# A change to a kernel

A Trainium2 kernel in raw Bass. Each change is traced through the code before it is run; then its result is given, and at the end why.

## The inputs

From the reference program:

~~~python
D_MODEL = 1024
BATCH = 1
SEQ = 256
DEPTH = 2
N_A_LAYERS = (DEPTH + 1) // 2
N_C_LAYERS = DEPTH // 2
D_FF = 4 * D_MODEL
EPS = 1e-6
NEG = -1e30
CONV_WIDTH = D_MODEL // 2
CONV_GROUPS = 8
CONV_K = 3
MLA_HEADS = 8
MLA_NOPE = 64
MLA_ROPE = 32
MLA_V = 64
MLA_KV_RANK = 256
MLA_Q_RANK = 3 * MLA_KV_RANK
ROPE_THETA = 10000.0
MLA_Q_BLOCK = 128
A_IN = 3 * CONV_WIDTH + MLA_Q_RANK + MLA_KV_RANK + MLA_ROPE
A_MIX = CONV_WIDTH + MLA_HEADS * MLA_V
NSA_HEADS = 16
NSA_GROUPS = 4
NSA_REP = NSA_HEADS // NSA_GROUPS
NSA_DH = 64
CMP_LEN = 32
CMP_STRIDE = 16
SLC_LEN = 64
N_SEL = 16
WINDOW = 512
NSA_Q_BLOCK = 32
FORCE_BONUS = 1e4
KV_W = NSA_GROUPS * NSA_DH
C_MIX = NSA_HEADS * NSA_DH
C_IN = C_MIX + 6 * KV_W + 3 * NSA_HEADS
CHUNK = 64
N_META = 16
PAD_FRONT = 128 - N_META
Q_BLOCK = 128
NORM_EPS = 1e-6
NEG_INF = -1e30
A_HEADS = 8
A_DIM = 64
IDX_HEADS = 8
IDX_DIM = 64
IDX_SCALE = (IDX_DIM ** -0.5) * (IDX_HEADS ** -0.5)
TOPK_MAX = 256
B_HEADS = 4
B_DK = 64
B_DV = 128
def setup_inputs(seed=0):
    out = dict(first_inputs(seed))
    for name, value in second_inputs(seed + 1).items():
        if name != "x":
            out[name + "_2"] = value
    return out
def setup_inputs(seed=0):
    import zlib
    import numpy as np
    out = dict(_drawn_inputs(seed))
    spreads = {}
    factors = {'a_q_norm': 6.515,
     'a_kv_norm': 4.178,
     'c_cmp_pe_k': 8.0,
     'rel_bias_2': 8.0,
     'norm_g_2': 3.895,
     'final_g_2': 2.878,
     'gla_gate_b_2': 5.421}
    for name, (base, spread) in spreads.items():
        noise = np.random.default_rng([zlib.crc32(name.encode()), seed]).standard_normal(out[name].shape)
        drawn = base * np.exp(spread * noise) if base else spread * noise
        out[name] = __import__('jax').numpy.asarray(drawn.astype(out[name].dtype))
    for name, factor in factors.items():
        out[name] = (out[name] * factor).astype(out[name].dtype)
    return out
~~~

## The kernel

This version passes the check below. Parts that the changes do not touch are left out, as marked.

~~~python
# ... lines 1 to 4 stand in the diff
F32 = mybir.dt.float32
F32R = mybir.dt.float32r
ALU = mybir.AluOpType
ACT = mybir.ActivationFunctionType
AX = mybir.AxisListType
P = 128
SEQ, D = 256, 1024
KD = D // P
META = 16
TT = SEQ + META
# ... lines 15 to 20 left out
MLA_H, MLA_NOPE, MLA_ROPE, MLA_QD = 8, 64, 32, 96
CONV_W = 512
Q_RANK, KV_RANK = 768, 256
NSA_H, NSA_G, NSA_R, DH = 16, 4, 4, 64
CMP_LEN, CMP_STRIDE = 32, 16
N_CMP = (SEQ - CMP_LEN) // CMP_STRIDE + 1
# ... lines 27 to 30 left out
GLA_H, DK, DV = 4, 64, 128
CHUNK = 64
SB_H = 8
N_CH = 1 + SEQ // CHUNK
CH_AT = [0] + [META + CHUNK * c for c in range(SEQ // CHUNK)]
CH_N = [META] + [CHUNK] * (SEQ // CHUNK)
TOK2 = [(0, META), (META, P), (META + P, P)]
CHUNK_TILES = 16
RING = 4
# ... lines 40 to 45 stand in the diff
        tiles.append((name, lead, list(rows), list(cols)))
    def align(n):
        while len(tiles) % n:
            tiles.append(None)
    def feature_major(name, lead, col_sets, rows=None, n_rows=None):
        rows = list(range(n_rows)) if rows is None else rows
        for cols in col_sets:
            for k in range(0, len(rows), P):
                tile(name, lead, rows[k:k + P], cols)
# ... lines 55 to 59 left out
    def spans(start, n):
        return [range(start + P * i, start + P * i + P) for i in range(n)]
    def mlp(layer):
        align(HALF)
        def up(j):
            for m in range(FF_STEP):
                feature_major("mlp_w1", layer, spans(P * (FF_STEP * j + m), 1), n_rows=D)
        def down(j):
            for m in range(KD):
                feature_major("mlp_w2", layer, spans(P * m, 1),
                              rows=list(range(P * FF_STEP * j, P * FF_STEP * (j + 1))))
        up(0)
        for j in range(FF_STEPS - 1):
            up(j + 1)
            down(j)
        down(FF_STEPS - 1)
# ... lines 76 to 79 left out
    feature_major("a_w_in", 0, spans(CONV_W, 4) + spans(2 * CONV_W, 4) + spans(0, 4), n_rows=D)
    feature_major("a_w_q_up", 0, [range(MLA_QD * h, MLA_QD * h + MLA_QD) for h in range(MLA_H)], n_rows=Q_RANK)
    feature_major("a_w_kv_up", 0, [[P * h + i for h in (2 * j, 2 * j + 1) for i in range(64)]
                                   for j in range(4)], n_rows=KV_RANK)
# ... lines 84 to 101 stand in the diff
    feature_major("w_in_ab_2", 0, [range(4168, 4184)], n_rows=D)
    feature_major("w_in_ab_2", 0, spans(2632, 4), n_rows=D)
    token_major("w_in_ab_2", 0, list(range(3144, 3656)), D)
    feature_major("w_in_ab_2", 0, spans(0, 4) + spans(512, 4), n_rows=D)
# ... lines 106 to 111 stand in the diff
    token_major("w_in_cd_2", 0, list(range(2560, 3072)), D)
    feature_major("w_in_cd_2", 0, spans(1024, 4) + spans(3072, 4), n_rows=D)
    feature_major("w_out_cd_2", 0, spans(0, 8), n_rows=D)
    align(CHUNK_TILES)
# ... lines 116 to 129 left out
PARAMS = {}
def param_plan():
    at = 0
# ... lines 133 to 143 left out
        at, n = PARAMS[name]
# ... lines 145 to 170 left out
    half = MLA_ROPE // 2
# ... lines 172 to 178 left out
    src = i.copy()
# ... lines 180 to 185 left out
    centre, end = start + (CMP_LEN - 1) / 2.0, start + CMP_LEN - 1
# ... lines 187 to 247 left out
    at, places = 0, {}
# ... lines 249 to 255 left out
        at, n = places[name]
        out[:a.shape[0], at:at + n] = a
    return out
class Mark:
    def __init__(self, sem, value, per=0, i=None):
        self.sem, self.value, self.per, self.i = sem, value, per, i
    def earlier(self, rounds=1):
        return Mark(self.sem, self.value - rounds * self.per, self.per, self.i)
class Counter:
    def __init__(self, sem):
        self.sem, self.n, self.per, self.i = sem, 0, 0, None
    def mark(self, ins, step=1):
        ins.then_inc(self.sem, step)
        self.n += step
        return Mark(self.sem, self.n, self.per, self.i)
# ... lines 271 to 276 left out
class Engine(Counter):
    def __init__(self, eng, sem):
        super().__init__(sem)
        self.eng, self.known = eng, {}
    def after(self, *marks):
        for m in marks:
            if m is None:
                continue
            if isinstance(m, (list, tuple)):
                self.after(*m)
            elif m.per:
                self.eng.wait_ge(m.sem, m.i * m.per + m.value)
            elif self.known.get(m.sem.name, 0) < m.value:
                self.eng.wait_ge(m.sem, m.value)
                self.known[m.sem.name] = m.value
def build(nc, weights, params_d, const_d, const2_d, x_d, out_d, by_distance_d, places, places2, tiles):
    n_chunks = weights.shape[0]
    with ExitStack() as ctx:
        def sb(name, shape, where=ctx, dtype=F32):
            return where.enter_context(nc.sbuf_tensor(name, shape, dtype))
        def sem(name):
            return ctx.enter_context(nc.semaphore(name))
        PE = Engine(nc.tensor, sem("pe_done"))
        V = Engine(nc.vector, sem("dve_done"))
        A = Engine(nc.scalar, sem("act_done"))
        G = Engine(nc.gpsimd, sem("pool_done"))
        SP = Engine(nc.sync, sem("sp_done"))
        freed = Counter(sem("half_freed"))
        split = Counter(sem("half_split"))
        arrived = [sem(f"chunk_arrived_{s}") for s in range(RING)]
        counters = (PE, V, A, G, freed)
        psum = ctx.enter_context(nc.psum_tensor("psum", [P, 8 * 512], F32))
        def bank(b, n=1):
            return psum[:, 512 * b:512 * (b + n)]
# ... lines 311 to 319 left out
        xT = sb("residual", [P, KD, TT])
        h_high = sb("operand_high", [P, KD, TT], dtype=F32R)
        h_low = sb("operand_low", [P, KD, TT], dtype=F32R)
        sq = sb("squares", [P, KD, TT])
        mT = sb("branch_out", [P, KD, TT])
# ... lines 325 to 330 stand in the diff
                return ident_s[:, :]
            at, n = places[name]
            return con[:, at:at + n]
        def C2(name):
            at, n = places2[name]
            return held["constants_2"][:, at:at + n]
        def param(name):
            at, n = PARAMS[name]
            return par[:, at:at + n]
        def stream_weights():
# ... lines 341 to 345 left out
            with nc.sync.Fori(0, full - 1) as r:
                for s in range(RING):
                    nc.sync.wait_ge(split.sem, r * (2 * RING) + 2 * (s + 1))
                    src = weights[bass.ds(r * RING + (RING + s), 1), :, :].rearrange("a p n -> (a p) n")
                    nc.sync.dma_start(ring[:, s, :], src).then_inc(arrived[s], 16)
            for c in range(full * RING, n_chunks):
                nc.sync.wait_ge(split.sem, 2 * (c - RING + 1))
                nc.sync.dma_start(ring[:, c % RING, :], weights[c]).then_inc(arrived[c % RING], 16)
        def split_into(high, low, src, waits, lower=None):
            A.after(waits)
# ... lines 356 to 359 left out
        class Stream:
# ... lines 361 to 363 left out
            def split_next(self):
# ... lines 365 to 371 left out
                A.after(Mark(arrived[s], 16 * (chunk // RING + 1), per * 16 * ROUND_HALVES // (2 * RING), self.round),
                        Mark(freed.sem, n - SPLITS + 1, per * ROUND_HALVES, self.round) if n >= SPLITS else None)
                V.after(A.mark(nc.scalar.copy(w_high[:, place, :], raw)))
                split.mark(nc.vector.tensor_tensor(w_low[:, place, :], raw, w_high[:, place, :].bitcast(F32), ALU.subtract))
            def take(self, n=1):
# ... lines 377 to 381 left out
                if self.round is None:
                    PE.after(Mark(split.sem, half + 1))
                elif t == 0:
                    PE.after(Mark(split.sem, half + 1, ROUND_HALVES, self.round))
# ... lines 386 to 399 left out
        W = Stream()
# ... lines 401 to 405 left out
        def all_wait():
            marks = [Mark(c.sem, c.n) for c in counters if c.n]
            for e in (PE, V, A, G):
                e.after(marks)
        def product(out, rhs, waits=(), ready=None):
            PE.after(waits)
# ... lines 412 to 419 left out
        class Banks:
            def __init__(self, ids):
                self.ids, self.n, self.read = list(ids), 0, {}
            def take(self, n=1):
                b = self.ids[self.n % len(self.ids)]
                self.n += n
                return b, [self.read.get(b + i) for i in range(n)]
            def readers(self, b, marks):
                self.read[b] = marks
        def project(n_tiles, rhs, width, banks, evacuate, waits=(), cols=P, ready=None):
            per_bank = 512 // width
            marks = []
            for m0 in range(0, n_tiles, per_bank):
                n = min(per_bank, n_tiles - m0)
                b, free = banks.take()
                for m in range(n):
                    done = product(bank(b)[:, m * width:(m + 1) * width], rhs, (waits, free), ready)
                view = bank(b)[0:cols, 0:n * width].rearrange("p (m n) -> p m n", m=n)
                read = evacuate(m0, n, view, done)
                banks.readers(b, read)
                marks.append(read)
            return marks
        def project_tokens(n_k, lhs, out_tiles, n_cols, waits=()):
            PE.after(waits)
            per = (n_cols + P - 1) // P
            for k in range(n_k):
                w = W.take(per)
                for out, first in out_tiles:
                    ins = multiply(out, [part[:, first:first + P] for part in lhs(k)], [part[:, 0:n_cols] for part in w],
# ... lines 449 to 465 left out
        def add_stats(sums, squares, first, last):
# ... lines 467 to 473 stand in the diff
            return PE.mark(add_stats(sums, sq[:, k, toks], k == 0, k == KD - 2))
        def pre_norm(gain, toks, x_marks, b=6, split_it=True, squared=None, stats=None):
            x_marks = list(x_marks) if isinstance(x_marks, (list, tuple)) and len(x_marks) == KD else [x_marks] * KD
            w = toks.stop - toks.start
            if stats is None:
                for k in range(0, KD, 2):
                    ready = square_pair(k, xT[:, k:k + 2, toks], toks, (x_marks[k], x_marks[k + 1]))
                    stats = pair_stats(k, bank(b)[:, 0:w], toks, ready)
            rstd = mT[:, 0, toks]
            if squared is not None:
                squared()
            V.after(inverse_root(bank(b)[:, 0:w], D, rstd, mT[:, 1, toks], stats), x_marks)
            marks, low = [], None
            for k in range(KD):
                v = V.mark(nc.vector.scalar_tensor_tensor(sq[:, k, toks], xT[:, k, toks], gain[:, k:k + 1],
                                                          rstd, ALU.mult, ALU.mult))
                if not split_it:
                    marks.append(v)
                    continue
                if low is not None:
                    marks.append(low())
                A.after(v)
                a = A.mark(nc.scalar.copy(h_high[:, k, toks], sq[:, k, toks]))
                def low(k=k, a=a, e=G if k % 2 else V):
                    e.after(a)
                    return e.mark(e.eng.tensor_tensor(h_low[:, k, toks], sq[:, k, toks], h_high[:, k, toks].bitcast(F32), ALU.subtract))
            if split_it:
                marks.append(low())
            return marks
        def operand(tiles_, toks):
            return [(h_high[:, k, toks], h_low[:, k, toks]) for k in tiles_]
        def keep_branch(pair, src, gain, done):
            s = square_pair(2 * pair, src.rearrange("p (m n) -> p m n", m=2), X1, done)
            for m in (2 * pair, 2 * pair + 1):
                v = V.mark(nc.vector.tensor_scalar(mT[:, m, X1], src[:, (m % 2) * SEQ:(m % 2 + 1) * SEQ], gain[:, m:m + 1], None, ALU.mult))
# ... lines 509 to 518 stand in the diff
                G.after(t)
# ... lines 520 to 527 stand in the diff
                for m in range(2):
                    done = product(bank(o)[:, m * SEQ:(m + 1) * SEQ], y_tiles, (waits, free))
                if squared is not None:
# ... lines 531 to 537 stand in the diff
                turn[0] += 1
                if turn[0] % 2:
                    V.after(done)
                    return V.mark(nc.vector.tensor_copy(dst(m0, n), view))
# ... lines 542 to 554 stand in the diff
                    for pair in range(2):
                        b = 2 * half + pair
                        for m in range(2):
                            done = product(bank(b)[:, m * SEQ:(m + 1) * SEQ], operand(range(KD), X1), ready=ready)
# ... lines 559 to 566 left out
                def down(half, made, each_bank=None):
                    PE.after(made)
                    for m in range(KD):
                        out = bank(4 + m // 2)[:, (m % 2) * SEQ:(m % 2 + 1) * SEQ]
                        for k in range(FF_STEP):
                            ins = multiply(out, W.take(), (hid_high[:, half, k, :], hid_low[:, half, k, :]), False, False)
# ... lines 573 to 585 left out
                with nc.Fori(0, rounds, engines=(mybir.EngineType.PE, mybir.EngineType.Activation,
# ... lines 587 to 590 left out
                    read1, made1 = up(1, Mark(V.sem, vec - 5, per_vec, i), Mark(freed.sem, used, ROUND_HALVES, i))
                    down0 = down(0, Mark(V.sem, vec, per_vec, i))
                    read0, made0 = up(0, Mark(V.sem, vec - 1, per_vec, i), down0)
# ... lines 594 to 599 left out
                all_made, all_down = Mark(V.sem, V.n), Mark(freed.sem, freed.n)
                read1, made1 = up(1, all_made, all_down)
                down(0, all_made)
                squares = []
                def result(pair, done):
                    if squares:
                        branch_stats(pair - 1, squares[-1], 0)
# ... lines 607 to 615 stand in the diff
            scores_b, turned_b = Banks((0, 1)), Banks((2, 3))
            raw, prob, turned, stat = bufs
            state = {}
            prob_free, raw_free, turned_free = [None] * PROBS, [None] * RAWS, [None] * TURNED
            PE.after(waits)
# ... lines 621 to 689 left out
        s_in = [sem(f"loaded_{i}") for i in range(6)]
        def load(n, dst, src):
            nc.scalar.dma_start(dst, src).then_inc(s_in[n], 16)
# ... lines 693 to 700 left out
        set_ones = G.mark(nc.gpsimd.memset(ones[:, :], 1.0))
        G.mark(nc.gpsimd.memset(zero_one[:, 0:1], 0.0))
        set_eps = G.mark(nc.gpsimd.memset(zero_one[:, 1:2], EPS))
# ... lines 704 to 709 stand in the diff
            nc.sync.dma_start(out_d, xT[:, :, toks]).then_inc(s_out, 16)
            nc.sync.wait_ge(s_out, 16)
        with ExitStack() as own:
# ... lines 713 to 719 left out
            qT = sb("a_q", [P, MLA_H, SEQ], own)
# ... lines 721 to 723 left out
            raw = sb("a_raw", [P, RAWS, 3 * P], own)
            prob = sb("a_prob", [P, PROBS, 3 * P], own)
# ... lines 726 to 734 stand in the diff
            e_kv = project(2, hk, SEQ, pb, copy_alternating(lambda m, n: kvn[:, m:m + n, :]))
            e_kr = project(1, hk, SEQ, pb, copy_alternating(lambda m, n: kr[64:96, None, :]), cols=MLA_ROPE)
            for e in (PE, A, V, G):
                e.after(have_par, have_con)
            S1 = slice(0, SEQ)
            def inner_norm(src, k0, n_t, gain, waits, width):
                A.after(waits)
                V.after(waits)
                s = A.mark(nc.scalar.activation(sq[:, 0:n_t, S1], src[:, :, :], ACT.Square))
                PE.after(s)
                for k in range(n_t):
                    ins = add_stats(bank(6)[:, 0:SEQ], sq[:, k, S1], k == 0, k == n_t - 1)
                rstd = mT[:, 0, S1]
                V.after(inverse_root(bank(6)[:, 0:SEQ], width, rstd, mT[:, 1, S1], PE.mark(ins)))
                marks = []
# ... lines 750 to 828 left out
            cur = {}
            def head_out(u):
# ... lines 831 to 833 left out
                half = slice(64 * (u % 2), 64 * (u % 2) + 64)
# ... lines 835 to 839 left out
                return bank(b)[half, 0:SEQ], True, True, cur["free"], (evacuate if u % 2 else None)
            y_conv = [split_into(h_high[:, k, X1], h_low[:, k, X1], yc[:, k, :], e_yc) for k in range(4)]
            causal_units(MLA_H, (raw, prob, turned, stat), (C("causal"), None), float(MLA_QD) ** -0.5,
                         lambda u: qT[0:MLA_QD, u, :], lambda u: kT[0:MLA_QD, u, :],
# ... lines 844 to 851 stand in the diff
            hid = sb("c_hidden", [64, 2, NSA_G * N_CMP], own)
            gel = sb("c_gelu", [64, 2, NSA_G * N_CMP], own)
            hv4 = sb("c_hidden_v", [64, NSA_G, NSA_R, CMP_PAD], own)
            kcz = sb("c_kc", [P, 2, NSA_G, N_CMP], own)
            vcb = sb("c_vc", [P, NSA_G, NSA_R, DH], own)
            kz = sb("c_k", [P, 2, 2, NSA_G, SEQ], own)
            val = sb("c_v", [P, 2, 2 * NSA_G * DH], own)
            gates = sb("c_gates", [P, 2, 3 * NSA_H], own)
            qT = sb("c_q", [P, KD, SEQ], own)
# ... lines 861 to 865 left out
            prob = sb("c_prob", [P, PROBS, 3 * P], own)
            turned = sb("c_turned", [P, TURNED, 3 * P], own)
# ... lines 868 to 874 stand in the diff
                V.after(done)
                dst = zT[:, m0 // 2].rearrange("p (m h) t -> p m h t", h=2)
                V.mark(nc.vector.tensor_copy(dst[:, :, 0, :], view[0:64]))
                return V.mark(nc.vector.tensor_copy(dst[:, :, 1, :], view[64:128]))
            e_z = project(4, hk, SEQ, pb, split_groups, ready=n)
            V.after(e_z, have_par)
            for j, pe in enumerate(("pe_k", "pe_v")):
                for half in range(2):
# ... lines 883 to 888 stand in the diff
                PE.after(free)
                w = W.take(8)
                for l in range(16):
                    for part in w:
                        ins = nc.tensor.matmul(bank(b)[0:64, 0:NSA_G * N_CMP], part[:, DH * l:DH * l + DH].bitcast(F32),
# ... lines 894 to 910 left out
            t = V.mark(nc.vector.tensor_scalar(gel[:], gel[:], 0.5, None, ALU.mult))
            V.after(t, zeroed)
# ... lines 913 to 928 stand in the diff
            A.after(done)
            A.mark(nc.scalar.copy(val[:, 0, :], bank(b0)))
# ... lines 931 to 952 left out
            src = bank(b)[0:64, 0:60].rearrange("p (g n) -> p g n", g=NSA_G)
# ... lines 954 to 958 left out
            for g in range(NSA_G):
                ins = nc.tensor.matmul(bank(b)[:, DH * g:DH * g + DH], hv4[:, g].rearrange("p r n -> p (r n)"), param("w2_v")[0:64],
# ... lines 961 to 963 left out
            for r in range(NSA_R):
                rows = slice(CMP_PAD * r, CMP_PAD * r + CMP_PAD)
                e_vc = V.mark(nc.vector.tensor_copy(vcb[rows, :, r, :], bank(b)[rows, 0:NSA_G * DH].rearrange("p (g d) -> p g d", g=NSA_G)))
            pb.readers(b, e_vc)
# ... lines 968 to 976 stand in the diff
            by_head = cs[:, :, :, :].rearrange("p t h n -> p (t h) n")
            tops = cst[:, :, :].rearrange("p t h -> p (t h)")
            spread_tops = tops[:, :, None].to_broadcast([P, 2 * NSA_H, N_CMP])
# ... lines 980 to 998 left out
            def turn_blocks():
                PE.after(e_pc)
                for t in range(2):
                    for g in range(NSA_G):
                        ins = nc.tensor.transpose(bank(6 + t)[:, P * g:P * g + P], pc[:, t, NSA_R * g:NSA_R * g + NSA_R, :].rearrange("p h n -> p (h n)"), C("ident"))
# ... lines 1004 to 1008 left out
            def head_out(u):
# ... lines 1010 to 1020 left out
                odd = (u // 2) % 2
# ... lines 1022 to 1032 left out
            causal_units(2 * NSA_H, (raw, prob, turned, stat), (C("distance"), lambda u: slope[u // 2]), None,
                         lambda u: qT[:, u // 4, :], lambda u: kz[:, u % 2, (u // 2) % 2, group(u), :], values,
                         lambda u: gates[:, :, NSA_H * (1 + u % 2) + u // 2], head_out, ())
        A.after([Mark(c.sem, c.n) for c in counters])
# ... lines 1037 to 1048 stand in the diff
        def evacuate_one(eng, out):
            def evacuate(m0, n, view, done):
                eng.after(done)
                if eng is A:
# ... lines 1053 to 1062 left out
        def tokens_by_chunk(dst, waits, banks):
            bs = [banks.take() for _ in TOK2]
            done = project_tokens(KD, lambda k: hk[k], [(bank(b), q0) for (b, _), (q0, nq) in zip(bs, TOK2)],
                                  512, [waits] + [f for _, f in bs])
# ... lines 1067 to 1074 left out
        def tokens_by_tile(dst, waits, banks):
            bs = [banks.take() for _ in TOK2]
            done = project_tokens(KD, lambda k: hk[k], [(bank(b), q0) for (b, _), (q0, nq) in zip(bs, TOK2)],
                                  512, [waits] + [f for _, f in bs])
# ... lines 1079 to 1084 left out
        def linear_attention(kind, qz, kt, kd, vals, turned_k, att, states, decay, mask, zeta, inter, oT, banks, waits, first_query):
# ... lines 1086 to 1119 left out
            for c in range(N_CH - 1):
# ... lines 1121 to 1123 left out
                for h in range(GLA_H):
                    half = 64 * (h % 2)
                    ins = nc.tensor.matmul(bank(b)[half:half + 64, DV * (h // 2):DV * (h // 2) + DV], turned_k[0:n, c, DK * h:DK * h + DK],
# ... lines 1127 to 1139 left out
            for h in range(GLA_H):
                b, free = banks.take()
                PE.after(free, list(att_mark.values()), state)
                for c in range(first_query, N_CH):
                    cols, n = slice(CH_AT[c], CH_AT[c] + CH_N[c]), CH_N[c]
                    ins = nc.tensor.matmul(bank(b)[:, cols], vals[0:n, c, DV * h:DV * h + DV], att[0:n, c, h, 0:n], start=True, stop=(c == 0))
                    if c > 0:
                        ins = nc.tensor.matmul(bank(b)[:, cols], states[:, c, h // 2], inter(h, cols), start=False, stop=True)
                done = PE.mark(ins)
                A.after(done)
                toks = slice(CH_AT[first_query], TT)
                e = A.mark(nc.scalar.copy(oT[:, h, toks], bank(b)[:, toks]))
# ... lines 1152 to 1160 stand in the diff
                    PE.after(free, ready[h])
                    done = PE.mark(nc.tensor.matmul(bank(b)[:, 0:w], ones[:, :], oT[:, h, toks], start=True, stop=True))
# ... lines 1163 to 1168 stand in the diff
                PE.after(A.mark(nc.scalar.activation(rstd, oT[:, h, toks], ACT.Square)))
                b, free = banks.take()
                PE.after(free)
                done = PE.mark(add_stats(bank(b)[:, 0:w], rstd, True, True))
                y = inverse_root(bank(b)[:, 0:w], DV, rstd, yT[:, t_tile + h, toks], done)
# ... lines 1174 to 1180 stand in the diff
                k = y_tile + h
                v = V.mark(nc.vector.scalar_tensor_tensor(yT[:, k, toks], oT[:, h, toks], 0.5, gate[:, h, :], ALU.mult, ALU.mult))
                last = split_into(h_high[:, k, toks], h_low[:, k, toks], yT[:, k, toks], v, G if h % 2 else V)
            return last
        with ExitStack() as own:
# ... lines 1186 to 1189 left out
            gb = sb("b_gate_b", [P, 4, TT], own)
# ... lines 1191 to 1196 left out
            relu_s = sb("b_relu", [P, 2, K2], own)
            top8 = sb("b_top8", [P, 2, 8], own)
# ... lines 1199 to 1205 stand in the diff
                V.after(done, zeroed)
                V.mark(nc.vector.tensor_copy(ikz[0:64, 0, :], view[:, 0, :]))
                return V.mark(nc.vector.tensor_copy(ikz[64:128, 1, :], view[:, 0, :]))
            e_ik = project(1, hk, TT, pb, both_halves, cols=64)
# ... lines 1210 to 1226 left out
            s_dist = sem("by_distance_written")
# ... lines 1228 to 1268 left out
            with ExitStack() as gla:
# ... lines 1270 to 1327 left out
                def gla_decay(j, c):
                    last = CH_AT[c] + CH_N[c] - 1
                    return [(slice(0, P), e1[:, j, last:last + 1])]
                marks = linear_attention("gla", lambda h, cols: qz[:, h, cols], kt, kd, vb, turned_k, att, states, gla_decay,
                                         lambda n: C2("within")[0:n, None, 0:n].to_broadcast([n, GLA_H, n]), None,
                                         lambda h, cols: qz[:, h, cols], oT, pb, None, 0)
                gla_through = [Mark(c.sem, c.n) for c in counters]
            with ExitStack() as att_own:
                bias = sb("d_bias", [P, DSA_H, BIAS_W], att_own)
                s_bias = sem("bias_loaded")
                G.after(gla_through, Mark(s_dist, 16))
# ... lines 1339 to 1345 stand in the diff
                        V.after(done)
                        V.mark(nc.vector.tensor_copy(dst[0:64, 2 * m0, :], view[0:64, 0, :]))
# ... lines 1348 to 1353 left out
                PE.after(Mark(s_dist, 16))
                e_gb = project(4, hk, TT, pb, twice_silu(lambda m: gb[:, m, :]))
                nc.scalar.preload_act_table_set("natural_log_exp_and_others")
                for _ in W.background:
# ... lines 1358 to 1364 stand in the diff
                t12 = sb("d_turned", [P, 2, 3 * P], att_own)
                t0 = sb("d_turned_meta", [META, 2, TT], att_own)
# ... lines 1367 to 1376 left out
                state, cur = {}, {}
                def scores(h):
# ... lines 1379 to 1381 left out
                    for c0, c1, sc, t, rows in parts:
                        q0 = TOK2[t][0]
                        ins = nc.tensor.matmul(bank(b)[0:rows, c0:c1], aq[:, h // 2, q0:q0 + rows], akz[:, h, 0:c1 - c0], start=True, stop=False)
                        sh = BIAS_SHIFT[t]
                        ins = nc.tensor.matmul(bank(b)[0:rows, c0:c1], C2("flip")[:, 0:rows], bias[:, h, sh:sh + c1 - c0], start=False, stop=True)
# ... lines 1387 to 1433 left out
                def weigh(h):
# ... lines 1435 to 1438 left out
                    b, half, vc = cur["b"], slice(64 * (h % 2), 64 * (h % 2) + 64), slice(64 * h, 64 * h + 64)
# ... lines 1440 to 1444 left out
                    if h % 2:
                        V.after(done)
                        v = V.mark(nc.vector.scalar_tensor_tensor(yT[:, h // 2, :], bank(b)[:, 0:TT], 0.5, ga[:, h // 2, :], ALU.mult, ALU.mult))
                        out_b.readers(b, v)
                        k = h // 2
# ... lines 1450 to 1455 stand in the diff
            made, late, stats = [], [], []
            def add_to_residual(m0, n, view, done):
                V.after(done)
                v = V.mark(nc.vector.tensor_tensor(xT[:, m0, :], view[:, 0, :], xT[:, m0, :], ALU.add))
                made.append(v)
                if m0 % 2:
                    if late:
                        k, ready = late.pop()
                        stats.append(pair_stats(k, bank(6)[:, 0:TT], T2, ready))
                    late.append((m0 - 1, square_pair(m0 - 1, xT[:, m0 - 1:m0 + 1, :], T2, made[-2:])))
                return v
            ab_through = [Mark(c.sem, c.n) for c in counters]
            PE.after(e_yb, cur["last"])
# ... lines 1469 to 1474 stand in the diff
            dqz = sb("e_dq", [P, SB_H, SEQ], own)
            dk = sb("e_dk", [P, 4, TT], own)
            dv = sb("e_dv", [P, 3, 512], own)
            G.after(ab_through)
            zeroed = G.mark(nc.gpsimd.memset(dqz[:], 0.0))
            n = pre_norm(param("norm_g")[:, 8:16], T2, x_done, stats=stats)
            all_wait()
            hk, hq = operand(range(KD), T2), operand(range(KD), X1)
            pb = Banks(range(8))
            with ExitStack() as ret:
# ... lines 1485 to 1489 left out
                xq = sb("r_q_xi", [P, GLA_H, TT], ret)
# ... lines 1491 to 1494 left out
                oT = sq[:, 0:GLA_H]
# ... lines 1496 to 1529 left out
                def ret_decay(j, c):
                    return [(slice(64 * half, 64 * half + 64), float(gamma[2 * j + half] ** CHUNK)) for half in range(2)]
                def zeta(c):
                    at = GLA_H * (0 if c == 0 else 1)
                    return C2("zeta")[0:CH_N[c], at:at + GLA_H]
# ... lines 1535 to 1541 stand in the diff
                        rows = slice(64 * half, 64 * half + 64)
                        dst = dqz[rows, 2 * m0:2 * m0 + 2 * n, :].rearrange("p (m h) t -> p m h t", h=2)[:, :, half, :]
# ... lines 1544 to 1548 left out
                def twice_silu_wide(dst):
# ... lines 1550 to 1552 left out
                        V.after(t)
                        return V.mark(nc.vector.scalar_tensor_tensor(dst[:, m0:m0 + n, :], dst[:, m0:m0 + n, :], 1.0, view, ALU.add, ALU.mult))
# ... lines 1555 to 1563 stand in the diff
                wt = sb("s_weights", [P, 3, 3 * P], st)
                ab0 = sb("s_abs_meta", [META, 3, SEQ], st)
                lg0 = sb("s_log_meta", [META, 3, SEQ], st)
                wt0 = sb("s_weights_meta", [META, 3, SEQ], st)
                minus = sb("s_minus_ones", [P, P], st)
                nc.scalar.preload_act_table_set("natural_log_exp_and_others")
                m1 = G.mark(nc.gpsimd.memset(minus[:], -1.0))
                PE.after(m1)
                zb, zb0, out_b = Banks((0, 1)), Banks((2, 3)), Banks((6, 7))
                sum_free, sum0_free = [None], [None]
                state, cur = {}, {}
# ... lines 1575 to 1628 left out
                def weigh(h):
# ... lines 1630 to 1640 left out
                    if h % 2:
                        V.after(done)
                        v = V.mark(nc.vector.scalar_tensor_tensor(yT[:, 4 + h // 2, X1], bank(cur["b"])[:, 0:SEQ], 0.5, gd[:, h // 2, :], ALU.mult, ALU.mult))
                        out_b.readers(cur["b"], v)
# ... lines 1645 to 1650 stand in the diff
                        weights_of(i - 2)
                    if i >= 3:
                        weigh(i - 3)
            late = []
# ... lines 1655 to 1662 left out
            x_done = project(KD, hq, SEQ, Banks(range(6)), add_x)
            x_done = [m for m in x_done for _ in range(2)]
            stats = pair_stats(*late.pop())
        o_done = pre_norm(param("final_g"), X1, x_done, split_it=False, stats=stats)
        SP.after(o_done)
        s_out = sem("result_written")
        nc.sync.dma_start(out_d, sq[:, :, X1]).then_inc(s_out, 16)
# ... lines 1670 to 1681 left out
    tiles = weight_plan()
# ... lines 1683 to 1699 left out
~~~

## The check

Each version is built for the chip and then run in the instruction-level simulator with its race detector on. The run must end, and the outputs must be finite and agree with the reference within bounds. A version can fail by a data race, a semaphore race, a deadlock, NaN or inf, wrong values, a read of memory that it has not written, or a refusal by the build. The simulator fills memory that was never written with NaN and refuses most reads of bytes that still belong to an earlier tile.

## Change 1, to the kernel above

~~~diff
--- before.py
+++ after.py
@@ -1,4 +1,5 @@
 from contextlib import ExitStack
+from itertools import chain
 import numpy as np
 import concourse.bass as bass
 from concourse import mybir
@@ -40,6 +41,7 @@
 HALF = CHUNK_TILES // 2
 SPLITS = 4
 ROUND_HALVES = 4 * FF_STEP
+STOP = 9
 def weight_plan():
     tiles = []
     def tile(name, lead, rows, cols):
@@ -84,18 +86,24 @@
     token_major("a_w_kv_up", 0, [P * h + 64 + i for h in range(8) for i in range(64)], KV_RANK)
     feature_major("a_w_out", 0, spans(0, 8), n_rows=D)
     mlp(0)
+    if STOP == 1:
+        align(CHUNK_TILES)
+        return tiles
     kv = NSA_H * DH
     feature_major("c_w_in", 0, spans(kv, 4), n_rows=D)
+    feature_major("c_w_in", 0, spans(kv + 512, 2) + spans(kv + 1024, 2), n_rows=D)
     align(8)
     tiles.extend([("cmp_w1", "k", i) for i in range(8)])
     tiles.extend([("cmp_w1", "v", i) for i in range(8)])
-    feature_major("c_w_in", 0, spans(kv + 512, 2) + spans(kv + 1024, 2), n_rows=D)
     token_major("c_w_in", 0, list(range(kv + 768, kv + 1024)) + list(range(kv + 1280, kv + 1536)), D)
     for k in range(KD):
         tile("c_w_in", 0, range(P * k, P * k + P), range(kv + 1536, kv + 1536 + 48))
     feature_major("c_w_in", 0, spans(0, 8), n_rows=D)
     feature_major("c_w_out", 0, spans(0, 8), n_rows=D)
     mlp(1)
+    if STOP == 2:
+        align(CHUNK_TILES)
+        return tiles
     feature_major("w_in_ab_2", 0, spans(2048, 4) + [range(2560, 2624)], n_rows=D)
     for k in range(KD):
         tile("w_in_ab_2", 0, range(P * k, P * k + P), range(2624, 2632))
@@ -106,6 +114,9 @@
     token_major("w_in_ab_2", 0, list(range(1024, 1536)), D)
     feature_major("w_in_ab_2", 0, spans(1536, 4) + spans(3656, 4), n_rows=D)
     feature_major("w_out_ab_2", 0, spans(0, 8), n_rows=D)
+    if STOP == 3:
+        align(CHUNK_TILES)
+        return tiles
     feature_major("w_in_cd_2", 0, spans(0, 4), n_rows=D)
     token_major("w_in_cd_2", 0, list(range(512, 1024)), D)
     feature_major("w_in_cd_2", 0, spans(1536, 4) + spans(2048, 4), n_rows=D)
@@ -325,6 +336,7 @@
         first_block = ctx.enter_context(ExitStack())
         con = sb("constants", [P, n_c1], first_block)
         held = {}
+        T2 = slice(0, TT)
         X1 = slice(META, TT)
         def C(name):
             if name == "ident":
@@ -467,7 +479,9 @@
             return nc.tensor.matmul(sums, ones[:, :], squares, start=first, stop=last, skip_group_check=True)
         def square_pair(k, src, toks, waits):
             A.after(waits)
-            V.after(A.mark(nc.scalar.activation(sq[:, k:k + 2, toks], src, ACT.Square)))
+            return add_pair(k, A.mark(nc.scalar.activation(sq[:, k:k + 2, toks], src, ACT.Square)), toks)
+        def add_pair(k, ready, toks):
+            V.after(ready)
             return V.mark(nc.vector.tensor_tensor(sq[:, k, toks], sq[:, k, toks], sq[:, k + 1, toks], ALU.add))
         def pair_stats(k, sums, toks, ready):
             PE.after(ready)
@@ -509,10 +523,10 @@
             return s, v
         def branch_stats(pair, squared, b):
             return pair_stats(2 * pair, bank(b)[:, 0:SEQ], X1, squared)
-        def add_branch(b, done):
+        def add_branch(b, done, toks, b_next):
             rstd = sq[:, KD - 2, X1]
             V.after(inverse_root(bank(b)[:, 0:SEQ], D, rstd, sq[:, KD - 1, X1], done))
-            x_marks = []
+            x_marks, late = [], []
             for k in range(0, KD, 2):
                 t = V.mark(nc.vector.tensor_tensor(mT[:, k:k + 2, X1], mT[:, k:k + 2, X1],
                                                    rstd[:, None, :].to_broadcast([P, 2, SEQ]), ALU.mult))
@@ -520,8 +534,12 @@
                 x_marks.append(G.mark(nc.gpsimd.tensor_tensor(xT[:, k, X1], xT[:, k, X1], mT[:, k, X1], ALU.add)))
                 V.after(t)
                 x_marks.append(V.mark(nc.vector.tensor_tensor(xT[:, k + 1, X1], xT[:, k + 1, X1], mT[:, k + 1, X1], ALU.add)))
-            return x_marks
-        def out_project(y_tiles, gain, waits, banks, b):
+                A.after(x_marks[k:k + 2])
+                late.append((k, A.mark(nc.scalar.activation(sq[:, k:k + 2, toks], xT[:, k:k + 2, toks], ACT.Square))))
+                if k:
+                    pair_stats(late[0][0], bank(b_next)[:, 0:toks.stop - toks.start], toks, add_pair(*late.pop(0), toks))
+            return x_marks, pair_stats(KD - 2, bank(b_next)[:, 0:toks.stop - toks.start], toks, add_pair(*late.pop(0), toks))
+        def out_project(y_tiles, gain, waits, banks, b, b_next):
             squared = None
             for pair in range(KD // 2):
                 o, free = banks.take()
@@ -531,7 +549,7 @@
                     branch_stats(pair - 1, squared, b)
                 squared, v = keep_branch(pair, bank(o), gain, done)
                 banks.readers(o, v)
-            return add_branch(b, branch_stats(KD // 2 - 1, squared, b))
+            return add_branch(b, branch_stats(KD // 2 - 1, squared, b), X1, b_next)
         def copy_alternating(dst):
             turn = [0]
             def evacuate(m0, n, view, done):
@@ -542,13 +560,13 @@
                 A.after(done)
                 return A.mark(nc.scalar.copy(dst(m0, n), view))
             return evacuate
-        def mlp(layer, gain_pre, gain_post, waits):
+        def mlp(layer, gain_pre, gain_post, waits, stats, toks, b_next):
             with ExitStack() as own:
                 hidden = sb(f"hidden_{layer}", [P, 2, FF_STEP, SEQ], own)
                 relu = sb(f"relu_{layer}", [P, 2, FF_STEP, SEQ], own)
                 hid_high = sb(f"hidden_high_{layer}", [P, 2, FF_STEP, SEQ], own, F32R)
                 hid_low = sb(f"hidden_low_{layer}", [P, 2, FF_STEP, SEQ], own, F32R)
-                ready = pre_norm(gain_pre, X1, waits, b=2)
+                ready = pre_norm(gain_pre, X1, waits, b=2, stats=stats)
                 zeroed = V.mark(nc.vector.memset(bank(4, 4), 0.0))
                 def up(half, bank_free, hidden_free, ready=None):
                     PE.after(bank_free)
@@ -607,9 +625,7 @@
                     squares.append(keep_branch(pair, bank(4 + pair), gain_post, done)[0])
                 PE.after(all_made, read1)
                 down(1, made1, result)
-                x_marks = add_branch(0, branch_stats(KD // 2 - 1, squares[-1], 0))
-                V.after(x_marks)
-                return x_marks
+                return add_branch(0, branch_stats(KD // 2 - 1, squares[-1], 0), toks, b_next)
         COLS = [(0, P), (P, 3 * P)]
         RAWS, PROBS, TURNED = 2, 4, 2
         def causal_units(units, bufs, bias_of, scale, queries, keys, values, gate_of, out_of, waits):
@@ -704,6 +720,7 @@
         PE.after(set_ones)
         A.after(set_eps)
         V.after(have_par, have_ident)
+        V.mark(nc.vector.tensor_copy(xT[:, :, 0:META], param("meta").rearrange("p (k n) -> p k n", k=KD)))
         def finish(toks, waits):
             SP.after(waits)
             s_out = sem("result_written")
@@ -726,9 +743,10 @@
             turned = sb("a_turned", [P, TURNED, 3 * P], own)
             stat = sb("a_stat", [P, PROBS, 8], own)
             def first_splits():
-                for _ in range(SPLITS):
+                for _ in range(SPLITS // 2):
                     W.split_next()
             n = pre_norm(param("norm_mix_pre")[:, 0:8], X1, [have_x[0]] * 4 + [have_x[1]] * 4, squared=first_splits)
+            first_splits()
             hk = operand(range(KD), X1)
             pb = Banks(range(6))
             e_q = project(6, hk, SEQ, pb, copy_alternating(lambda m, n: qn[:, m:m + n, :]), ready=n)
@@ -844,8 +862,12 @@
                          lambda u: (val[:, 0, 64 * u:64 * u + 64], val[:, 1, 64 * u:64 * u + 64]),
                          None, head_out, (roped, e_kro, e_v, e_kT))
             ob = Banks((6, 7, 0, 1))
-            x_done = out_project(operand(range(KD), X1), param("norm_mix_post")[:, 0:8], (y_conv, cur["last"]), ob, 4)
-        x_done = mlp(0, param("norm_mlp_pre")[:, 0:8], param("norm_mlp_post")[:, 0:8], x_done)
+            x_done, stats = out_project(operand(range(KD), X1), param("norm_mix_post")[:, 0:8], (y_conv, cur["last"]), ob, 4, 2)
+        x_done, stats = mlp(0, param("norm_mlp_pre")[:, 0:8], param("norm_mlp_post")[:, 0:8], x_done, stats, X1, 6)
+        if STOP == 1:
+            finish(X1, x_done)
+            assert W.at == len(tiles) or all(t is None for t in tiles[W.at:]), (W.at, len(tiles))
+            return
         with ExitStack() as own:
             zT = sb("c_z", [64, 2, NSA_G, SEQ], own)
             blk = sb("c_blocks", [P, 2, NSA_G, N_CMP, 16], own)
@@ -868,7 +890,7 @@
             stat = sb("c_stat", [P, PROBS, 8], own)
             for e in (kcz, kz, vcb, hv4, pc):
                 zeroed = G.mark(nc.gpsimd.memset(e[:], 0.0))
-            n = pre_norm(param("norm_mix_pre")[:, 8:16], X1, x_done)
+            n = pre_norm(param("norm_mix_pre")[:, 8:16], X1, x_done, stats=stats)
             hk = operand(range(KD), X1)
             pb = Banks(range(6))
             def split_groups(m0, n, view, done):
@@ -883,6 +905,16 @@
                     src = zT[:, j, :, 16 * half:16 * half + 16 * N_CMP].rearrange("p g (n l) -> p g n l", l=16)
                     emb = param(pe)[0:64, None, None, 16 * half:16 * half + 16].to_broadcast([64, NSA_G, N_CMP, 16])
                     e_blk = V.mark(nc.vector.tensor_tensor(blk[64 * half:64 * half + 64, j], src, emb, ALU.add))
+            def split_keys(m0, n, view, done):
+                V.after(done, zeroed)
+                br = m0 // 2
+                for odd in range(2):
+                    src = view[64 * odd:64 * odd + 64]
+                    to = [kz[64 * half:64 * half + 64, br, half].rearrange("p (m h) t -> p m h t", h=2)[:, :, odd, :] for half in range(2)]
+                    v = V.mark(nc.vector.tensor_copy(to[0], src))
+                    v = V.mark(nc.vector.tensor_copy(to[1], src))
+                return v
+            e_k = project(4, hk, SEQ, pb, split_keys)
             PE.after(e_blk)
             for j in range(2):
                 b, free = pb.take()
@@ -913,16 +945,6 @@
             e_hv4 = V.mark(nc.vector.tensor_copy(hv4[:, :, :, 0:N_CMP],
                                                  gel[:, 1, :].rearrange("p (g n) -> p g n", g=NSA_G)[:, :, None, :]
                                                  .to_broadcast([64, NSA_G, NSA_R, N_CMP])))
-            def split_keys(m0, n, view, done):
-                V.after(done, zeroed)
-                br = m0 // 2
-                for odd in range(2):
-                    src = view[64 * odd:64 * odd + 64]
-                    to = [kz[64 * half:64 * half + 64, br, half].rearrange("p (m h) t -> p m h t", h=2)[:, :, odd, :] for half in range(2)]
-                    v = V.mark(nc.vector.tensor_copy(to[0], src))
-                    v = V.mark(nc.vector.tensor_copy(to[1], src))
-                return v
-            e_k = project(4, hk, SEQ, pb, split_keys)
             b0, f0 = pb.take()
             b1, f1 = pb.take()
             done = project_tokens(KD, lambda k: hk[k], [(bank(b0), 0), (bank(b1), P)], 512, (f0, f1))
@@ -968,9 +990,9 @@
             PE.after(e_qT, e_kc)
             all_wait()
             for t in range(2):
-                for h in range(NSA_H):
-                    ins = nc.tensor.matmul(bank(6 + t)[:, N_CMP * h:N_CMP * h + N_CMP], qT[:, h // 2, P * t:P * t + P],
-                                           kcz[:, h % 2, h // NSA_R, :], start=True, stop=True)
+                for j in range(NSA_H // 2):
+                    ins = nc.tensor.matmul(bank(6 + t)[:, 2 * N_CMP * j:2 * N_CMP * (j + 1)], qT[:, j, P * t:P * t + P],
+                                           kcz[:, :, 2 * j // NSA_R, :], start=True, stop=True)
             done = PE.mark(ins)
             n_all = NSA_H * N_CMP
             by_tile = cs[:, :, :, :].rearrange("p t h n -> p t (h n)")
@@ -1037,12 +1059,13 @@
         first_block.close()
         con2 = held["constants_2"] = sb("constants_2", [P, n_c2])
         have_con2 = load(5, con2[:, :], const2_d)
-        x_done = out_project(operand(range(KD), X1), param("norm_mix_post")[:, 8:16], cur["last"], Banks((6, 7, 0, 1)), 4)
-        x_done = mlp(1, param("norm_mlp_pre")[:, 8:16], param("norm_mlp_post")[:, 8:16], x_done)
-        T2 = slice(0, TT)
-        V.after(have_con2)
-        meta_in = V.mark(nc.vector.tensor_copy(xT[:, :, 0:META], param("meta").rearrange("p (k n) -> p k n", k=KD)))
-        for e in (PE, A, G):
+        x_done, stats = out_project(operand(range(KD), X1), param("norm_mix_post")[:, 8:16], cur["last"], Banks((6, 7, 0, 1)), 4, 2)
+        x_done, stats = mlp(1, param("norm_mlp_pre")[:, 8:16], param("norm_mlp_post")[:, 8:16], x_done, stats, T2, 6)
+        if STOP == 2:
+            finish(X1, x_done)
+            assert W.at == len(tiles) or all(t is None for t in tiles[W.at:]), (W.at, len(tiles))
+            return
+        for e in (PE, A, G, V):
             e.after(have_con2)
         yT = mT
         hk = operand(range(KD), T2)
@@ -1152,9 +1175,8 @@
                 banks.readers(b, e)
                 out.append(e)
             return out
-        def head_norm(oT, toks, marks, banks, t_tile, centre):
+        def head_norm(oT, toks, ready, banks, t_tile, centre):
             w = toks.stop - toks.start
-            ready = list(marks)
             if centre:
                 for h in range(GLA_H):
                     b, free = banks.take()
@@ -1163,6 +1185,7 @@
                     V.after(done)
                     ready[h] = V.mark(nc.vector.scalar_tensor_tensor(oT[:, h, toks], bank(b)[:, 0:w], -1.0 / DV, oT[:, h, toks], ALU.mult, ALU.add))
                     banks.readers(b, ready[h])
+                    yield
             for h in range(GLA_H):
                 rstd = sq[:, GLA_H + h, toks]
                 A.after(ready[h])
@@ -1174,7 +1197,7 @@
                 banks.readers(b, y)
                 V.after(y)
                 ready[h] = V.mark(nc.vector.tensor_tensor(oT[:, h, toks], oT[:, h, toks], rstd, ALU.mult))
-            return ready
+                yield
         def gate_heads(oT, toks, marks, gate, y_tile):
             V.after(marks)
             for h in range(GLA_H):
@@ -1199,7 +1222,7 @@
             dist = gb[0:DSA_H, 0:2, :].rearrange("p a n -> p (a n)")
             for e in (ikz, akz):
                 zeroed = G.mark(nc.gpsimd.memset(e[:], 0.0))
-            n = pre_norm(param("norm_g")[:, 0:8], T2, [(m, meta_in) for m in x_done])
+            n = pre_norm(param("norm_g")[:, 0:8], T2, x_done, stats=stats)
             pb = Banks(range(6))
             e_iq = project(4, hk, TT, pb, evacuate_one(A, lambda m: iq[:, m, :]), ready=n)
             def both_halves(m0, n, view, done):
@@ -1339,7 +1362,7 @@
                 skew = bass.AP(by_distance_d.tensor, TOEP_0 - P - META - (P - 1), [[1, P], [TOEP_N, DSA_H], [1, BIAS_W]])
                 nc.gpsimd.dma_start(bias[:, :, :], skew).then_inc(s_bias, 16)
                 have_bias = Mark(s_bias, 16)
-                marks = head_norm(oT, T2, marks, pb, 4, False)
+                W.background = chain(head_norm(oT, T2, marks, pb, 4, False), W.background)
                 e_aq = project(4, hk, TT, pb, evacuate_one(A, lambda m: aq[:, m, :]))
                 def pad_heads(dst):
                     def evacuate(m0, n, view, done):
@@ -1358,7 +1381,6 @@
                     pass
                 A.after(e_gb)
                 PE.after(e_ga, e_gb)
-                e_yb = gate_heads(oT, T2, (marks, e_gb), gb, 4)
                 UC = K1 + K2 + META
                 raw = sb("d_raw", [P, 2, UC], att_own)
                 prob = sb("d_prob", [P, 4, UC], att_own)
@@ -1450,6 +1472,8 @@
                         cur["last"] = split_into(h_high[:, k, :], h_low[:, k, :], yT[:, k, :], v)
                 stages = [(2, row_weights), (0, scores), (0, exponentials), (2, normalise), (3, turn), (4, weigh)]
                 for i in range(DSA_H + 4):
+                    if i == 2:
+                        e_yb = gate_heads(oT, T2, (marks, e_gb), gb, 4)
                     for lag, stage in stages:
                         if 0 <= i - lag < DSA_H:
                             stage(i - lag)
@@ -1469,6 +1493,10 @@
             x_done = project(KD, hk, TT, Banks(range(6)), add_to_residual)
             k, ready = late.pop()
             stats = pair_stats(k, bank(6)[:, 0:TT], T2, ready)
+        if STOP == 3:
+            finish(X1, x_done)
+            assert W.at == len(tiles) or all(t is None for t in tiles[W.at:]), (W.at, len(tiles))
+            return
         with ExitStack() as own:
             gc = sb("e_gate_c", [P, 4, SEQ], own)
             gd = sb("e_gate_d", [P, 4, SEQ], own)
@@ -1535,7 +1563,7 @@
                 marks = linear_attention("ret", lambda h, cols: qz[:, h, cols], kt, kt, vc, turned_k, att, states, ret_decay,
                                          lambda n: C2("decay_within").rearrange("p (h t) -> p h t", h=GLA_H)[0:n, :, 0:n], zeta,
                                          lambda h, cols: xq[:, h, cols], oT, pb, v, 1)
-                marks = head_norm(oT, X1, marks, pb, 0, True)
+                W.background = head_norm(oT, X1, marks, pb, 0, True)
                 def scaled_pad(m0, n, view, done):
                     V.after(done, zeroed)
                     for half in range(2):
@@ -1555,9 +1583,10 @@
                     return evacuate
                 e_gc = project(4, hq, SEQ, pb, twice_silu_wide(gc))
                 e_gd = project(4, hq, SEQ, pb, twice_silu_wide(gd))
+                for _ in W.background:
+                    pass
                 A.after(e_gd)
                 PE.after(e_gc, e_gd)
-                e_yc = gate_heads(oT, X1, (marks, e_gd), gc, 0)
             with ExitStack() as st:
                 ab = sb("s_abs", [P, 3, 3 * P], st)
                 lg = sb("s_log", [P, 3, 3 * P], st)
@@ -1645,6 +1674,8 @@
                         k = 4 + h // 2
                         cur["last"] = split_into(h_high[:, k, X1], h_low[:, k, X1], yT[:, k, X1], v)
                 for i in range(SB_H + 3):
+                    if i == 2:
+                        e_yc = gate_heads(oT, X1, (marks, e_gd), gc, 0)
                     if i < SB_H:
                         softplus(i)
                     if 2 <= i <= SB_H + 1:
~~~

### Trace

1. Hunks in order.
 - Import `chain`; `STOP = 9` with early returns.
 - Weight plan: the 4 slc/win key column sets move ahead of the `cmp_w1` tiles.
 - `T2` is defined early; `square_pair` is split into itself and `add_pair`.
 - `add_branch` also squares the new residual and accumulates stats in `bank(b_next)`.
 - `mlp` takes `stats, toks, b_next` and loses `V.after(x_marks)`.
 - The meta copy into `xT[:, :, 0:META]` moves to the start.
 - `first_splits` runs twice with half the count.
 - `project(4, hk, SEQ, pb, split_keys)` moves ahead of the compression matmuls.
 - Compressed scores use 30-column matmuls.
 - `head_norm` becomes a generator run through `W.background`; `gate_heads` moves to `i == 2` of both head loops.

2. STOP branches. 9 matches none of 1, 2, 3, so all are dead code.

3. Weight order. Old plan: 32 tiles, align, 16 cmp, 32 key tiles. New plan: 64 tiles, align(8), 16 cmp. The consumer takes `e_z` (4*8=32), `e_k` (32), then two `W.take(8)`. The orders agree. All counts are multiples of 8, so the total and the start of `mlp(1)` are unchanged, and so are the half and chunk numbers that its loop marks rely on.

4. Banks in the compression block. SEQ width gives two tiles per bank: z on 0,1; keys on 2,3; cmp on 4,5; then `b0,b1` on 0,1, whose free marks are the z readers. Formerly keys and cmp were swapped, but six takes precede b0 either way. `split_keys` waits `done, zeroed`, and `zeroed` is the last G memset, so kz is zeroed first. hk readiness was awaited by `e_z` with `ready=n`. This closes.

5. Late stats in `add_branch`, by hand. k=0: A waits both x marks and squares tiles 0,1; nothing is popped. k=2: two entries; `late[0][0]` is evaluated as 0 before the pop, so `pair_stats(0, ...)` runs with `add_pair(0, ...)`. k=6: pair 4 goes. The return handles `KD-2`=6, which carries `stop`. Start at k=0 and stop at 6 are correct.

6. Does the A write of `sq[:, 6:8]` at k=6 clobber `rstd = sq[:, KD - 2, X1]` too soon? The last reader of rstd is V's multiply for k=6. `A.after(x_marks[k:k+2])` contains a later V mark, so the reader has finished. The temporary in tile 7 is older still. Branch stats read `sq` on PE before `done`, which V awaited. Closed.

7. Bank of the new stats. After `out_project`, `b_next`=2, and `pre_norm(..., b=2, stats=stats)` reads bank 2. Output tiles use 6,7,0,1 and branch sums bank 4. Earlier bank 2 readers on A or V precede the A square and V add that PE waits for. After `mlp`, `b_next`=6 matches the default `b=6`. Bank 6 held pair 2 of the down products; its V and A reads come before those same marks. Widths: X1 gives 256, T2 gives 272, both under 512 fp32.

8. MLP bank reuse: `up` on banks 2,3 comes after `ready`, which follows V's read of bank 2. The `memset(bank(4, 4), 0.0)` follows the bank 4 stats read on V. By the Trainium skill's PSUM page, zero data with no first flag gives the same result whether the bit is set or clear.

9. Removed `V.after(x_marks)`. In the next `pre_norm`, `inverse_root` writes `mT[:, 0]` before the explicit x wait, because arguments are evaluated first. G reads `mT[:, 0, X1]` in its add. Is that ordered? inverse_root takes `stats`; PE waited for V's add, V for A's square, A for the G mark. The chain closes it. G's memsets of buffers placed over `hidden` follow `G.after(t)`, and t follows the last PE product.

10. Meta columns. The new T2 squares in `mlp(1)` read `xT[:, :, 0:META]`. The writer is now the early V copy after `V.after(have_par, have_ident)`; `param` reads `par`. A's wait on a later V count covers it, and intermediate writes to xT use X1. The V wait on con2 reappears in `for e in (PE, A, G, V)`. The x load's lines are left out.

11. Splits: 2+2=4 still precede the first `take`; PE waits the split count. No cycle.

12. Scores: head 2j+half occupied columns 15*(2j+half). Now columns 30j..30j+30 come from `kcz[:, :, 2 * j // NSA_R, :]`, order half then n. j=7: columns 210..240, group 3, as h=14,15. The rhs is [P,2,15] with a positive step, writing a contiguous 30 columns; element counts agree and SBUF fp32 is legal for TensorE.

13. `head_norm` generator. It alters `ready` in place, and that is the list `marks` which the linear attention returned as `out`. So after the drain `marks[h]` names the normalised heads. Both sites have `for _ in W.background: pass` before gating. In the ret block the drain comes before the stack closes.

14. Could background takes wrap onto a held bank of `pb`? A project holds one bank, leaving five. The DSA norm makes 4 takes, starting with 32 aq tiles. The ret norm makes 8 takes over dq (32 tiles) and dk (32) before dv holds three banks. The stepping rate is in left-out lines; three held banks leave three free even for a straggler or two. Each take waits the stored reader. Inserting matmuls into another bank's group leaves its bits alone, since the skill's zero region is one bank. No printed line shows a wrap.

15. Scratch: norm uses `sq[:, 4+h]` and `yT[:, t_tile+h]`, with t_tile 4 for DSA and 0 for ret. The `weigh` outputs occupy yT 0..3 and 4..7 respectively, so they are disjoint from the gated tiles.

16. `gate_heads` at i=2. It writes h_high tiles 4..7 (DSA) or 0..3 (ret). All projections reading them ended before `e_gb`/`e_gd`, which A awaited. ret's oT is `sq[:, 0:GLA_H]`, still live inside `st`; gc belongs to `own`. DSA's oT was already used after the gla stack closed. `e_yb` is set before `PE.after(e_yb, cur["last"])`, since the loop reaches i=11. Whether hidden stages touch sq is not printed.

17. Forecast: no fault follows from the printed lines. The riskiest new access is A's late square over `sq[:, 6:8]`, where rstd lives; `A.after(x_marks[k:k+2])` closes it. What remains open is the background stepping against the three held banks. A pass is expected.

Verdict before the run: it passes the check (chance of passing: 79 in 100).

### Result

The version failed with a data race.

~~~text
RaceCondition: Single-core race (core 0)
READ(r_q_xi) without proper synchronization with prior op WRITE(s_minus_ones) which is Pool instruction #66, but this READ is only synchronized with Pool instructions through #65.
Prior Instruction I-10021 :  PL Memset wait:S[half_freed]>=247 out=[dt.float32@s_minus_ones_set:[[128, 128], [1, 128]]] mode=Const constant=3212836864  update:S[pool_done]++1
Current Instruction I-9306 :  PE Matmult out=[dt.float32@psum_set+3792:[[4096, 128], [1, 64]]] in=[dt.float32@r_q_xi_set+480:[[1088, 128], [1, 64]], dt.float32@r_states_set+1024:[[1280, 128], [1, 128]]] start_tensor_calc=False stop_tensor_calc=True tile_size=(128, 128) tile_position=(0, 0)  update:S[pe_done]++1
~~~

## Trying a fix

The memset of `minus` (`s_minus_ones`, Pool instruction #66) overlaps bytes of `xq` (`r_q_xi`), which PE still reads in the `inter` matmul I-9306 of `linear_attention`. The PE read is covered only through Pool #65. `ret` has closed, so `st` reuses its space, but closing a stack orders no engine. Before the change `gate_heads(oT, X1, (marks, e_gd), gc, 0)` stood ahead of that memset; its odd heads gave Pool a subtract behind A's copy, V's gating and `e_gd`, hence behind those matmuls. Moving the call to `i == 2` removed this. The memset's printed wait, `half_freed` at 247, is likely left from the earlier `all_wait()`. Pool must wait for the work issued in `ret` before its memset, as `G.after(gla_through, ...)` does at the other reuse. A wait there keeps the late gating.

~~~diff
--- before.py
+++ after.py
@@ -1597,4 +1597,5 @@
                 minus = sb("s_minus_ones", [P, P], st)
                 nc.scalar.preload_act_table_set("natural_log_exp_and_others")
+                G.after([Mark(c.sem, c.n) for c in counters])
                 m1 = G.mark(nc.gpsimd.memset(minus[:], -1.0))
                 PE.after(m1)
~~~

Pool now waits for every counted PE, V and A instruction issued before the memset, so the `r_q_xi` read and the other `ret` accesses precede it. The awaited increments all stand earlier, so `PE.after(m1)` closes no cycle, and no space is added. A's and V's first writes in `st` follow `e_gd` through A's wait and PE's scores. The remaining risk is a hidden stage before `i == 2` that touches `sq`, or a fault further on. Chance of passing: 83 in 100.

The patched version passed the check.

The run confirms that the added `G.after` removes the race; the patched version was not run on a chip. It cures the fault. It also orders Pool behind the `gc` and `gd` projections, so the memset can no longer overlap them; the late `gate_heads` stays. The try states as fact "its odd heads gave Pool a subtract" and the forecast "follow `e_gd`" for V's first writes; both rest on left-out lines and are likely only.

## Why change 1 failed

The rule comes from the message and the code: a write into reused bytes must be ordered after the old tile's last reads and writes, on whichever engine they run, in this kernel directly or through a chain of waits. Before the change, what protected the memset was the early `gate_heads` call, which passed `G` to `split_into` for odd heads and so likely put Pool behind the attention matmuls. A chip could give wrong results: the Trainium skill's overview says that engines run in parallel and meet only at semaphores, so -1.0 could replace queries before they are read.

The trace in hindsight. Step 16 went wrong. It followed `gate_heads` to `i == 2` and checked h_high, oT and gc, but never asked which wait left Pool along with the call. The next printed Pool instruction after the old place is the memset of `minus`, with no `G.after` of its own. The printed `split_into(..., G if h % 2 else V)` showed that the moved call involved Pool. Step 9 had made this very check for buffers placed over `hidden`, yet step 16 did not repeat it.

Step 14 also erred: in the ret block `pb = Banks(range(8))`, so one held bank leaves seven and three held leave five. Its counts of five and three fit only a six-bank pool. Step 17 forecast no fault from the printed lines, which was wrong, and named background stepping as the open risk. The patched version leaves that stepping as it was and passes.

To carry over. When a call is moved past the opening of a stack that reuses SBUF, list the waits each engine loses with it, then check that every engine's first write into the new buffers still follows the last reads and writes of the old buffers on the same bytes.
